# A change to a kernel

A Trainium2 kernel in raw Bass for eight cores. Each change is traced through the code before it is run; then its result is given, and at the end why.

## The inputs

From the reference program:

~~~python
D_MODEL = 1024
BATCH = 8
SEQ = 2048
DEPTH = 2
CHUNK = 128
A_GROUPS = 4
A_GROUP_DIM = 128
A_WIDTH = A_GROUPS * A_GROUP_DIM
B_HEADS = 4
B_HEAD_DIM = 64
B_VDIM = 2 * B_HEAD_DIM
B_WIDTH = B_HEADS * B_VDIM
Q_BLOCK = 128
C_WINDOWS = (2, 4, 8, 16)
C_GROUPS = len(C_WINDOWS)
C_GROUP_DIM = 128
C_WIDTH = C_GROUPS * C_GROUP_DIM
N_BRANCH = 3
BRANCH_WIDTH = 512
IN_A = 2 * A_WIDTH
IN_Q = B_HEADS * 2 * B_HEAD_DIM
IN_K = B_HEADS * 2 * B_HEAD_DIM
IN_V = B_WIDTH
IN_C = C_WIDTH
IN_G = N_BRANCH * D_MODEL
IN_TOTAL = IN_A + IN_Q + IN_K + IN_V + IN_C + IN_G
SPLITS = tuple(int(s) for s in np.cumsum([IN_A, IN_Q, IN_K, IN_V, IN_C]))
D_FF = -(-8 * D_MODEL // (3 * 256)) * 256
EPS = 1e-6
kernel_name = "hybrid_gated_gmlp_diffattn_pool_block"
def setup_inputs(seed: int = 0) -> dict:
    key = jax.random.key(seed)
    ks = jax.random.split(key, 24)
    f32 = jnp.float32
    nrm = lambda k, shape, scale: jax.random.normal(k, shape, f32) * scale
    gain = lambda k, shape: 1.0 + 0.05 * jax.random.normal(k, shape, f32)
    L = DEPTH
    return {
        "x": jax.random.normal(ks[0], (BATCH, SEQ, D_MODEL), f32),
        "norm_mix_pre": gain(ks[1], (L, D_MODEL)),
        "w_in": nrm(ks[2], (L, D_MODEL, IN_TOTAL), D_MODEL ** -0.5),
        "gmlp_norm_g": gain(ks[3], (L, A_WIDTH)),
        "gmlp_norm_b": nrm(ks[4], (L, A_WIDTH), 0.02),
        "gmlp_w_s": nrm(ks[5], (L, A_GROUPS, CHUNK, CHUNK), CHUNK ** -0.5),
        "gmlp_b_s": gain(ks[6], (L, A_GROUPS, CHUNK)),
        "lambda_q1": nrm(ks[7], (L, B_HEAD_DIM), 0.1),
        "lambda_k1": nrm(ks[8], (L, B_HEAD_DIM), 0.1),
        "lambda_q2": nrm(ks[9], (L, B_HEAD_DIM), 0.1),
        "lambda_k2": nrm(ks[10], (L, B_HEAD_DIM), 0.1),
        "diff_subln_g": gain(ks[11], (L, B_VDIM)),
        "pool_w": nrm(ks[12], (L, C_GROUPS, C_GROUP_DIM, C_GROUP_DIM), C_GROUP_DIM ** -0.5),
        "pool_scale": gain(ks[13], (L, C_WIDTH)),
        "w_branch": nrm(ks[14], (L, N_BRANCH, BRANCH_WIDTH, D_MODEL), BRANCH_WIDTH ** -0.5),
        "w_out": nrm(ks[15], (L, D_MODEL, D_MODEL), D_MODEL ** -0.5),
        "norm_mix_post": gain(ks[16], (L, D_MODEL)),
        "norm_ffn_pre": gain(ks[17], (L, D_MODEL)),
        "w_ffn_in": nrm(ks[18], (L, D_MODEL, 2 * D_FF), D_MODEL ** -0.5),
        "w_ffn_out": nrm(ks[19], (L, D_FF, D_MODEL), D_FF ** -0.5),
        "norm_ffn_post": gain(ks[20], (L, D_MODEL)),
    }
~~~

## The kernel

This version passes the check below. Parts that the changes do not touch are left out, as marked.

~~~python
import math
from contextlib import ExitStack
import numpy as np
import concourse.bass as bass
import concourse.mybir as mybir
from concourse.bass_utils import run_bass_kernel_spmd
F32 = mybir.dt.float32
BF16 = mybir.dt.bfloat16
AF = mybir.ActivationFunctionType
ALU = mybir.AluOpType
AX = mybir.AxisListType
D = 1024
# ... lines 13 to 15 left out
NSLOT = 4
SLOT = 2048
NXR = 3
RESERVE = 24.0
# ... lines 20 to 25 stand in the diff
RING = (5, 6, 7)
O_BANK = 4
def lambda_init_fn(layer_idx):
    return 0.8 - 0.6 * math.exp(-0.3 * layer_idx)
class Counts:
# ... lines 31 to 38 left out
        self.before = {}
        self.bank = {}
        self.last_in_bank = {}
        self.ring = list(RING)
    def inc(self, sem, key, by=1):
        self.n[sem] = self.n.get(sem, 0) + by
        self.at[sem, key] = self.n[sem]
        return self.sems[sem], by
    def ev(self, sem, key):
        if self.strict and (sem, key) not in self.at:
            raise KeyError((sem, key))
        return self.sems[sem], self.at.get((sem, key), 0)
    def take(self, key, bank=None, hold=False):
        if bank is None:
            bank = self.ring.pop(0)
            if not hold:
                self.ring.append(bank)
        self.before[key] = self.last_in_bank.get(bank)
        self.last_in_bank[bank] = key
        self.bank[key] = bank
# ... lines 59 to 63 left out
    def free(self, key):
        was = self.before[key]
        if was is None:
            return None, 0
        if was not in self.freed:
            if self.strict:
                raise KeyError(was)
            return None, 0
        return self.ev(*self.freed[was])
class Idle:
    def wait_ge(self, sem, value):
        return self
    def then_inc(self, sem, value=1):
        return self
    def matmul(self, *a, **k):
        return self
# ... lines 80 to 101 left out
    def dma_start(self, *a, **k):
        return self
# ... lines 104 to 109 left out
    def wait_ge(self, sem, value):
        if sem is None or value <= self.passed.get(sem.name, 0):
            return
        self.passed[sem.name] = value
        self.e.wait_ge(sem, value)
# ... lines 115 to 136 left out
class Order:
# ... lines 138 to 140 left out
    def __init__(self, first=None):
        self.first = first
# ... lines 143 to 147 left out
        self.order = {"act": [], "dve": [], "pool": [], "sp": []}
        self.free = {"act": 0.0, "dve": 0.0, "pool": 0.0, "sp": 0.0}
# ... lines 150 to 152 left out
        self.after = {}
# ... lines 154 to 163 left out
        self.evac = {}
        self.gating = 0
        self.xr = 0
        self.label = {}
        self.att = None
        self.by = {}
# ... lines 170 to 175 stand in the diff
        self.backlog[engine] += dur
        item = [engine, label, dur, urgent, self.n, mb, table, 0.0]
        missing = [x for x in needs if x not in self.done]
        for x in needs:
            if x in self.done:
                item[7] = max(item[7], self.done[x] + self.LAG)
        if missing:
            self.held[label] = [item, len(missing)]
            for x in missing:
                self.after.setdefault(x, []).append(label)
        else:
            self.able[engine].append(item)
        return label
# ... lines 189 to 199 left out
        for engine, items in self.able.items():
# ... lines 201 to 209 left out
        engine, label, dur, urgent, n, mb, table, ready = item
# ... lines 211 to 217 left out
        self.free[engine] = start + dur
# ... lines 219 to 230 left out
        while label not in self.done:
# ... lines 232 to 244 left out
    def item(self, label, dur, needs=(), frees=None, hold=False, held=False):
# ... lines 246 to 263 left out
    def event(self, label, dur, needs, frees, then=None):
# ... lines 265 to 287 left out
    def dense(self, label, dur, block, needs=(), frees=None, hold=False, held=False):
# ... lines 289 to 303 left out
    def force(self, *kinds):
        while any(e[0][0] in kinds for e in self.events):
            self.run_event(next(e for e in self.events if e[0][0] in kinds))
    def copy_out(self, key, engine=None):
        if engine is None:
            engine = min(("act", "dve"), key=lambda e: max(self.free[e], self.now) + self.backlog[e])
        self.evac[key] = engine + "_copy"
        return self.op(engine, ("ev", key), 0.62 if engine == "act" else 0.7, 0, [("pe", key)])
    def sums(self, kind, s, t, which, needs, then):
        label = ("SS", kind, s, t, which)
        rs = ("rs", kind, s, t, which)
# ... lines 315 to 318 left out
    def tail(self, kind, s, t, then_h):
        def summed():
            last = kind == "f" and STAGES[s - 1][0] == 1
            for oc in range(8):
                n = None
# ... lines 324 to 341 stand in the diff
    def h(self, kind, s, t):
        for oc in range(8):
            self.op("dve", ("h", kind, s, t, oc), 0.78, 1, [("rs", kind, s, t, "x")])
# ... lines 345 to 360 left out
    def qk_needs(self):
# ... lines 362 to 364 left out
        u, c, first, n, last = a["qk"][a["i"]]
# ... lines 366 to 381 left out
    def qk(self):
# ... lines 383 to 386 left out
        u, c, first, n, last = a["qk"][a["i"]]
# ... lines 388 to 390 left out
        label = ("qk", s, u, c)
        self.item(label, 0.06 + 0.5e-3 * n + (0.15 if last else 0.0), needs)
        was = unit_before(s, u)
        free = [("wk",) + was + ((len(key_chunks(STAGES[was[0]][1], was[1] // 4)) - 1),)] if was else []
        m = self.op("dve", ("max", s, u, c), 0.2 + 2.0e-3 * n + (0.25 if c and last else 0.0), 1, [("pe", label)] + free)
        was = part_before(s, u, c)
        free = [("pe", ("pv",) + was)] if was else []
        over = [("f",) + sums_before(s, u)] if sums_before(s, u) else []
        if last and c == 0:
            free = free + over
# ... lines 401 to 403 left out
        if last:
            need = [x]
            if c:
                need += over
                wd = self.op("pool", ("wd", s, u), 0.4, 1, [m])
                need.append(self.op("act", ("ee", s, u), 0.25, 1, [wd], table=("exp", "ln")))
            w = self.op("pool", ("w", s, u), 0.35 * c + 2.6 if c else 1.7, 1, need)
            nblk = H * 8 + qb + 1
# ... lines 412 to 418 stand in the diff
        need, u, r, nb, last = self.att["pv"][0]
        values = [("ev", ("V", s - 1 if STAGES[s][1] and k < 8 else s, k % 8)) for k in range(4 * r, 4 * r + nb)]
# ... lines 421 to 426 left out
        label = ("pv", s, u, r)
# ... lines 428 to 442 left out
    def proj(self, s, what, i, t):
        feature = what in ("K", "Q", "gu")
        key = (what, s, i, t) if feature else (what, s, i)
        t2 = t if feature else i // 4
        needs = [("h", "i", s, t2, 7) if s < 2 else ("h", "f", s - 1, t2, 7)]
        if not feature:
            self.use((s, what, 0), key)
            if self.first:
                needs.append(("load", self.place[s, what, 0]))
        self.dense(key, 8 * self.MM, (s, what, i // 2 if feature else 1), needs, ("ev" if what not in ("gu", "gv") else "gelu", key))
        return key
    def qkv(self, s, total):
# ... lines 455 to 486 stand in the diff
            if True:
                i = self.gating
                self.gating += 1
                need = [("h", "o", s - 1, t, 7)]
                G, U = ("FG", s, j, t), ("FU", s, j, t)
                th, gm, ga = ("th", G, i), ("gm", s, j, t, i), ("ga", s, j, t, i)
                self.label["t", i] = gm
                self.label["ga", s, j, t] = ga
                before = [self.label["t", i - 2]] if i >= 2 else []
                self.dense(G, 8 * self.MM, (s, "fin", j), need, gm)
                self.op("act", th, 0.62, 0, [("pe", G)] + before, table=("exp", "gelu"))
# ... lines 498 to 504 stand in the diff
            sc = ("sc", "f", s, t, oc)
            for p in range(2):
# ... lines 507 to 515 left out
    def gmlp_pool(self, s):
        for g in range(4):
# ... lines 518 to 524 stand in the diff
            g = self.op("act", ("gelu", key), 0.62, 0, [("pe", key)] + before, table=("gelu",))
# ... lines 526 to 532 stand in the diff
        def pp(ch):
            key = self.proj(s, "pp", ch, None)
            e = self.copy_out(key, "act")
# ... lines 536 to 545 left out
        for ch in range(1, 8):
# ... lines 547 to 551 left out
    def gate_group(self, s, dc, t, branch, G, B, blocks, done, needs):
# ... lines 553 to 555 left out
        before = [self.label["t", i - 2]] if i >= 2 else []
        th = ("th", G, i)
# ... lines 558 to 562 left out
    def norm_end(self, s, t):
        if s == 0:
            return "h", "i", 1, t, 7
        return ("xn", "f", s, t, 7, self.last_xn[s, t]) if s == 3 else ("h", "f", s, t, 7)
# ... lines 567 to 572 stand in the diff
                    G, B = ("G", s, dc, t, branch), ("B", s, dc, t, branch)
                    mg = ("mg", s, dc, t, branch, i)
                    def needs():
                        if dc == 0:
                            self.until_event(*([("mx", s, 4 * t + k) for k in range(4)] if branch == 0 else
                                               [("pm", s, 4 * t + k) for k in range(4)] + [("pw", s, g, t) for g in range(4)]))
                        return [("ya", s, 4 * t + 3)] if branch == 0 else [("ev", ("pw", s, g, t)) for g in range(4)]
                    th = self.gate_group(s, dc, t, branch, G, B, ((s, "G02", dc), (s, "B02", dc)), mg, needs)
                    self.op("dve", mg, 0.7, 0, [th, ("pe", B)] + [self.norm_end(s, t2) for t2 in range(2)] + ([("store", "f", s, t, oc) for oc in (1, 3, 5, 7)] if s and STAGES[s - 1][0] == 0 and branch == 0 else []))
                    if branch == 2:
                        self.op("dve", ("mac", s, dc, t, i), 0.7, 0.5, [mg])
                        self.label["t", i] = ("mac", s, dc, t, i)
    def until_event(self, *labels):
        for label in labels:
            for e in list(self.events):
# ... lines 588 to 618 stand in the diff
            sc = ("sc", "o", s, t, oc)
            self.dense(key, 8 * self.MM, self.pass_of(s, "out", oc // 2, t), [self.label["mc", s, 7, t]], sc)
            self.op("act", sc, 0.62, 0, [("pe", key)])
# ... lines 622 to 633 stand in the diff
            for m, block in enumerate(self.first.loads):
                needs = []
                if m >= NSLOT:
                    needs = [("pe", self.first.block_item[self.first.loads[m - NSLOT]])]
                elif m:
# ... lines 639 to 650 stand in the diff
                self.ffn_out(s)
            self.paused = True
            self.gmlp_pool(s)
# ... lines 654 to 661 stand in the diff
        self.force("SS")
        while True:
# ... lines 664 to 671 left out
    for what in ("K", "V", "Q", "pp", "gv", "gu"):
# ... lines 673 to 676 left out
    for oc in range(8):
        for p in range(2):
            names["fout", oc, p] = 1408
    for dc in range(8):
# ... lines 681 to 687 left out
def build_program():
    nc = bass.Bass("TRN2", target_bir_lowering=False)
    dt_in = lambda name, shape: nc.dram_tensor(name, shape, F32, kind="ExternalInput").ap()
    xTd = dt_in("xT", [4, 128, 8, 512])
# ... lines 692 to 702 left out
    outd = nc.dram_tensor("outT", [4, 128, 8, 512], F32, kind="ExternalOutput").ap()
    xmd = [nc.dram_tensor(f"xm{l}", [4, 128, 8, 512], F32).ap() for l in range(2)]
    x1d = nc.dram_tensor("x1", [4, 128, 8, 512], F32).ap()
    es = ExitStack()
    sb = lambda name, shape, dt: es.enter_context(nc.sbuf_tensor(name, shape, dt))
    KT = sb("KT", [128, 4, S_LEN], BF16)
    V = sb("V", [128, 16, 512], BF16)
    QY = sb("QY", [128, 4, 1024], BF16)
    HB = sb("HB", [128, 2, 8, 1024], BF16)
    R6 = sb("R6", [128, 22528], BF16)
    R7 = sb("R7", [128, 8, 1024], F32)
    WS = sb("WS", [128, NSLOT, SLOT], BF16)
    PB = sb("PB", [128, PLACES, 2, 512], BF16)
    XR = sb("XR", [128, NXR, 512], F32)
    TG = sb("TG", [128, 2, 512], F32)
    TM = sb("TM", [128, 2, 512], F32)
    YB = sb("YB", [128, 512], BF16)
    VN = sb("VN", [128, 2, 512], BF16)
# ... lines 721 to 730 left out
    wsT = sb("wsT_s", [128, 4, 128], BF16)
    wpl = sb("wpl", [128, 4, 128], BF16)
    rows = sb("rows", [1, 512], BF16)
    ones = sb("ones", [128, 128], BF16)
# ... lines 735 to 737 left out
    ps = es.enter_context(nc.psum_tensor("ps", [128, 8, 512], F32))
    names = [
        "pe_mm", "pe_half", "pe_ss", "pe_qk", "pe_pv", "pe_yt",
        "act_copy", "act_th", "act_sc", "act_sq", "act_rs", "act_exp", "act_ee", "act_oc", "act_y", "act_ye", "act_gelu", "act_lam",
# ... lines 742 to 749 stand in the diff
    ev, inc = C.ev, C.inc
    plan = Order(Order())
    order = plan.order
# ... lines 753 to 755 left out
    ub, yA, yC, pooled, mb = r6(0, 4), r6(8192, 4), r6(12288, 4), r6(16384, 4), r6(0, 8)
    zc = R6[:, 4096:8192].rearrange("p (c e) -> p c e", c=8)
    vall = R6[:, 20480:22528].bitcast(F32).rearrange("p (c e) -> p c e", c=2)
    xo0 = R6[:, 8192:16384].bitcast(F32).rearrange("p (c t) -> p c t", c=8)
    xo1 = R6[:, 16384:22528].bitcast(F32).rearrange("p (c t) -> p c t", c=6)
    gbc = TG
    lamb = TG[:].rearrange("p a b -> p (a b)")[:, 0:512].rearrange("p (l c) -> p l c", l=2)
    def bank(b):
        return ps[:, b, :]
# ... lines 765 to 772 left out
    def part(s, u, c, comp):
        first, n = key_chunks(STAGES[s][1], u // 4)[c]
        return PB[:, PART_AT[s, u, c] % PLACES, comp, 0:n]
    def tile_of(t):
        return slice(t * 512, (t + 1) * 512)
# ... lines 778 to 782 left out
        return X(s) if kind in ("o", "i") else Y(s)
    def over_rms(kind, t):
        return bank(t) if kind == "o" else TM[:, t, :]
    def tokens(kind, s, t):
        half = s if kind == "i" else STAGES[s if kind == "o" else s - 1][1]
        return half * 2 + t
    def layer(kind, s):
        return 0 if kind == "i" else STAGES[s if kind == "o" else s - 1][0]
# ... lines 791 to 797 left out
    def x_rows(dram, oc, tk, n=1):
        return dram[tk, :, oc:oc + n, :]
    def pool_program(e):
# ... lines 801 to 871 left out
        work = {"load": load, "wd": differences, "w": weights, "f": f, "rst": rst}
        g.wait_ge(*ev("dve_const", 0))
        for n, (name, *args) in enumerate(order["pool"]):
            work[name](*args)
            if n == NSLOT - 1:
                e.dma_start(out=ident[:], in_=identd).then_inc(*inc("IDENT", 0, 16))
                e.dma_start(out=mask[:], in_=maskd).then_inc(*inc("MASK", 0, 16))
                tables(0)
                e.dma_start(out=pm[:].rearrange("p a b -> p (a b)"), in_=pmd).then_inc(*inc("PM", 0, 16))
            if name == "rst" and args == [1, 7]:
                tables(1)
    def sp_program(e):
        p = Waits(e)
        def x0(half, t, oc):
            if half:
# ... lines 887 to 929 stand in the diff
            else:
                p.wait_ge(*ev("dve_lam", (1, "s2")))
# ... lines 932 to 945 stand in the diff
            pe.wait_ge(*ev(f"WS{plan.place[block] % NSLOT}", block))
        def group(key, pairs):
            b = C.take(key)
            pe.wait_ge(*C.free(key))
            for i, (lh, rh) in enumerate(pairs):
                mm = e.matmul(bank(b), lh, rh, start=i == 0, stop=i == len(pairs) - 1)
            mm.then_inc(*inc("pe_mm", key))
# ... lines 953 to 975 left out
        def ffn_out(s, oc, t, part):
# ... lines 977 to 979 left out
            if part == 0:
                pe.wait_ge(*ev("dve_ga", (s, 21, t)))
                C.take(key, hold=True)
                pe.wait_ge(*C.free(key))
# ... lines 984 to 999 left out
            group(("G", s, dc, t, i), [(w[:, kc, :], X(s)[:, kc, tile_of(t)]) for kc in range(8)])
        def branch(s, dc, t, i):
# ... lines 1002 to 1007 left out
            else:
                w = slot(block)[:, 0:1024].rearrange("p (i k c) -> p i k c", i=2, k=4)[:, i // 2]
                src = yC if i else yA
                if i == 0:
                    pe.wait_ge(*ev("dve_ya", (s, 4 * t + 3)))
                else:
                    for g in range(4):
                        key = ("pw", s, g, t)
                        pe.wait_ge(*ev(plan.evac[key], key))
            group(("B", s, dc, t, i), [(w[:, wc, :], src[:, wc, tile_of(t)]) for wc in range(4)])
        def out_proj(s, t, oc):
            block = plan.pass_of(s, "out", oc // 2, t)
            loaded(block)
            pe.wait_ge(*ev("dve_mc", (s, 7, t)))
            w = slot(block).rearrange("p (k c) -> p k c", k=8)
            fs = slice((oc % 2) * 128, (oc % 2 + 1) * 128)
            group(("O", s, t, oc), [(w[:, kc, fs], mb[:, kc, tile_of(t)]) for kc in range(8)])
        def sums(kind, s, t, which):
# ... lines 1026 to 1028 left out
            pe.wait_ge(*C.free(key))
            for c in range(8):
                mm = e.matmul(bank(C.bank[key]), ones[:], h_buffer(kind, s)[:, c, tile_of(t)], start=c == 0, stop=c == 7)
            mm.then_inc(*inc("pe_ss", key))
        def mix(s, ch):
            key = ("mx", s, ch)
            C.take(key)
# ... lines 1036 to 1048 stand in the diff
            half = STAGES[s][1]
            C.take(key)
            pe.wait_ge(*ev("PM", 0))
# ... lines 1052 to 1054 left out
            pe.wait_ge(*C.free(key))
            for g in range(4):
                gs = slice(g * 128, (g + 1) * 128)
                o = ps[:, C.bank[key], gs]
                if half == 0 and ch == 0:
                    mm = e.matmul(o, zc[:, 0, gs], pm[:, 8 + g, :], start=True, stop=True)
                else:
                    prev = zc[:, ch - 1, gs] if ch else carry[:, gs]
                    e.matmul(o, zc[:, ch, gs], pm[:, g, :], start=True, stop=False)
                    mm = e.matmul(o, prev, pm[:, 4 + g, :], start=False, stop=True)
            mm.then_inc(*inc("pe_mm", key))
        def pool_w(s, g, t):
            key = ("pw", s, g, t)
            C.take(key)
            pe.wait_ge(*ev("WPL", STAGES[s][0]))
            pe.wait_ge(*ev("act_copy", ("pm", s, 4 * t + 3)))
            pe.wait_ge(*C.free(key))
            e.matmul(bank(C.bank[key]), wpl[:, g, :], pooled[:, g, tile_of(t)], start=True, stop=True).then_inc(*inc("pe_mm", key))
        def qk(s, u, c):
# ... lines 1074 to 1081 left out
            pe.wait_ge(*ev(plan.evac[key], key))
            key = ("K", s - 1 if H and first < 1024 else s, h, first // 512 % 2)
            pe.wait_ge(*ev(plan.evac[key], key))
# ... lines 1085 to 1122 left out
        work = {
            "start": start, "SS": sums, "F": ffn_out, "G": gate, "B": branch, "O": out_proj, "mx": mix, "pm": pool_windows,
            "pw": pool_w, "qk": qk, "pv": pv, "yt": yt,
        }
# ... lines 1127 to 1136 left out
        what, s = key[0], key[1]
# ... lines 1138 to 1150 left out
        src = bank(C.bank[key])
        return src.rearrange("p (g t) -> p g t", g=4) if key[0] == "pm" else src
    def act_program(e):
        a = Waits(e)
        def run(sem, key, out, in_, func, scale=1.0, bias=0.0):
# ... lines 1156 to 1214 left out
        def ee(s, u):
            a.wait_ge(*ev("pool_wd", (s, u)))
            run("act_ee", (s, u), stat(s, u, 2), stat(s, u, 2), AF.Exp)
        def oc(s, qb):
            a.wait_ge(*ev("pe_pv", (s, qb * 4 + 3, (STAGES[s][1] * 8 + qb) // 4)))
# ... lines 1220 to 1232 left out
        def ye(s, qb):
            key = ("yt", s, qb)
            l = STAGES[s][0]
            a.wait_ge(*ev("pe_yt", (s, qb)))
# ... lines 1237 to 1242 stand in the diff
            if what == "gu":
                out = ub[:, i, tile_of(key[3])]
            else:
                out = vall[:, i % 2, :]
                if i >= 2:
# ... lines 1248 to 1254 stand in the diff
            if name == "exp" and first:
                first = False
# ... lines 1257 to 1259 left out
    def dve_program(e):
# ... lines 1261 to 1265 left out
        def spatial(l):
            d.wait_ge(*ev("WST", l))
            d.wait_ge(*ev("TRI", l))
            for g in range(4):
                tt("dve_ws", l if g == 3 else (l, g), wsT[:, g, :], wsT[:, g, :], VN[:, 0, 0:128], ALU.mult)
        def lambdas():
            for l in range(2):
# ... lines 1273 to 1277 left out
                e.reduce_sum(out=lamc[:, l, 2:3], in_=v[:, 0:64], axis=AX.X).then_inc(*inc("dve_lam", (l, "s1")))
                e.reduce_sum(out=lamc[:, l, 3:4], in_=v[:, 128:192], axis=AX.X).then_inc(*inc("dve_lam", (l, "s2")))
# ... lines 1280 to 1286 left out
        def evac(key):
            out, scale = copied(key)
            d.wait_ge(*ev("pe_mm", key))
# ... lines 1290 to 1300 left out
        def ga(s, j, t, i):
            key = ("FU", s, j, t)
            d.wait_ge(*ev("dve_gm", ("n", i)))
            d.wait_ge(*ev("pe_mm", key))
            tt("dve_ga", (s, j, t), aT[:, j, tile_of(t)], TM[:, i % 2, :], bank(C.bank[key]), ALU.mult)
            C.frees(key, "dve_ga", (s, j, t))
        def mg(s, dc, t, branch, i):
            key = ("B", s, dc, t, branch)
            d.wait_ge(*ev("act_th", ("G", s, dc, t, branch)))
            d.wait_ge(*ev("pe_mm", key))
            if branch == 0:
                out = R7[:, dc, tile_of(t)]
                if s and STAGES[s - 1][0] == 0:
                    d.wait_ge(*ev(f"ST{t}", ("f", s)))
                elif s:
                    d.wait_ge(*ev(f"OUT{t}", (s, 7)))
            else:
                out = TM[:, i % 2, :]
                for t2 in range(2):
                    if s == 3:
                        d.wait_ge(*ev("dve_xn", ("f", s, t2, 7)))
                    else:
                        d.wait_ge(*ev("dve_h", ("f", s, t2, 7) if s else ("i", 1, t2, 7)))
                if dc or t:
                    d.wait_ge(*ev("dve_mac", (s, dc, 0) if t else (s, dc - 1, 1)))
            stt("dve_gm", ("n", i), out, TG[:, i % 2, :], 1.0, bank(C.bank[key]), ALU.add, ALU.mult)
            C.frees(key, "dve_gm", ("n", i))
        def mac(s, dc, t, i):
            m = R7[:, dc, tile_of(t)]
            d.wait_ge(*ev("dve_gm", ("n", i)))
            tt("dve_mac", (s, dc, t), m, m, TM[:, i % 2, :], ALU.add)
        def mc(s, dc, t, i):
            key = ("B", s, dc, t, 1)
            d.wait_ge(*ev("act_th", ("G", s, dc, t, 1)))
            d.wait_ge(*ev("pe_mm", key))
# ... lines 1336 to 1343 left out
            d.wait_ge(*ev("dve_gm", ("n", i)))
            tt("dve_mc", (s, dc, t), mb[:, dc, tile_of(t)], TM[:, i % 2, :], R7[:, dc, tile_of(t)], ALU.add)
            C.at["dve_mc", ("n", i)] = C.at["dve_mc", (s, dc, t)]
        def row_max(s, u, c):
            first, n = key_chunks(STAGES[s][1], u // 4)[c]
# ... lines 1349 to 1351 left out
            if was:
                d.wait_ge(*ev("dve_w", was + (len(key_chunks(STAGES[was[0]][1], was[1] // 4)) - 1,)))
            e.tensor_reduce(out=stat(s, u, 0)[:, :, c], in_=ps[:, b:b + 2, 0:n], axis=AX.X, op=ALU.max, negate=True).then_inc(
                *inc("dve_max", (s, u, c)))
            if c and c == len(key_chunks(STAGES[s][1], u // 4)) - 1:
                d.wait_ge(*ev("dve_max", (s, u, c)))
                e.tensor_reduce(out=low(s, u), in_=stat(s, u, 0), axis=AX.X, op=ALU.min).then_inc(*inc("dve_max", (s, u, "all")))
# ... lines 1359 to 1372 left out
        def xn(kind, s, t, oc, n):
# ... lines 1374 to 1377 left out
            if kind == "f":
                res = XR[:, n % NXR, :]
# ... lines 1380 to 1392 stand in the diff
                C.at["dve_xn", ("n", n)] = C.at["dve_xn", (kind, s, t, oc)]
        def h(kind, s, t, oc):
# ... lines 1395 to 1404 left out
        def vn(s, ch):
            v = vall[:, ch % 2, :]
            d.wait_ge(*ev("GBC", s))
            d.wait_ge(*ev("dve_bn", (s, ch)))
            stt("dve_vn", (s, ch, "g"), v, v, gst[:, ch % 2, 6:7], gbc[:, 0, :], ALU.subtract, ALU.mult)
            d.wait_ge(*ev("dve_vn", (s, ch, "g")))
            d.wait_ge(*ev("pool_rst", (s, ch)))
            if ch >= 2:
                d.wait_ge(*ev("pe_mm", ("mx", s, ch - 2)))
            elif ch == 0:
                d.wait_ge(*ev("dve_ws", STAGES[s][0]))
            stt("dve_vn", (s, ch), VN[:, ch % 2, :], v, gst[:, ch % 2, 8:9], gbc[:, 1, :], ALU.mult, ALU.add)
        def ya(s, ch):
            key = ("mx", s, ch)
            d.wait_ge(*ev("pe_mm", key))
# ... lines 1420 to 1427 left out
        work = {
            "ev": evac, "gm": gm, "ga": ga, "mg": mg, "mac": mac, "mc": mc, "max": row_max, "wk": combine, "xn": xn, "h": h, "bn": bn, "vn": vn,
            "ya": ya, "carry": carry_over,
        }
# ... lines 1432 to 1460 left out
    C.strict = True
# ... lines 1462 to 1495 left out
        for what, c0 in (("K", 1536), ("Q", 1024), ("gu", 0)):
            for b in range(2):
                put((what, b), wi[:, :, c0 + 256 * b:c0 + 256 * (b + 1)])
        for what, c0 in (("V", 2048), ("gv", 512), ("pp", 2560)):
# ... lines 1500 to 1503 left out
        for oc in range(8):
            for p in range(2):
                put(("fout", oc, p), wfo[:, 11 * p:11 * p + 11, oc * 128:(oc + 1) * 128])
        for dc in range(8):
# ... lines 1508 to 1515 left out
def _pack(inputs):
    f = lambda a: np.ascontiguousarray(np.asarray(a, dtype=np.float32))
    L = 2
# ... lines 1519 to 1529 left out
    wsT = f(np.transpose(f(inputs["gmlp_w_s"]), (0, 3, 1, 2)).reshape(L, 128, 512))
# ... lines 1531 to 1548 left out
~~~

## The check

Each version is built for the chip and then run in the instruction-level simulator with its race detector on. The run must end, and the outputs must be finite and agree with the reference within bounds. A version can fail by a data race, a semaphore race, a deadlock, NaN or inf, wrong values, a read of memory that it has not written, or a refusal by the build. The simulator fills memory that was never written with NaN and refuses most reads of bytes that still belong to an earlier tile. The race detector takes semaphore waits and drains, with what follows from them, as order. Queue order serves between TensorE's matmuls and transposes, except in the row-tile case below; on another engine it does not order a compute instruction's write after an earlier compute instruction's read, whatever the distance. It also counts as data races, when nothing orders them, two engines on one PSUM bank and 32-partition quadrant, reads included; two matmuls from different row tiles of one tiling mode into one bank and quadrant; and two Pool instructions in which different Q7 cores both read or both write the same 16 partitions, the cores being counted from each operand's start partition. A wait on an engine's compute instruction covers its earlier compute instructions. Most reads of SBUF or PSUM bytes last written under another tensor's name are refused, padding included.

## Change 1, to the kernel above

~~~diff
--- before.py
+++ after.py
@@ -20,6 +20,7 @@
 NCOL = 40
 PLACES = 9
 UNITS = 4
+XO_STEP = (1, 2, 4, 5, 7, 8, 10, 11, 12)
 PACE = {"FG": 0.8, "FU": 0.8, "F": 1.35, "G": 0.7, "B": 0.7}
 C_WINDOWS = (2, 4, 8, 16)
 STAGES = [(0, 0), (0, 1), (1, 0), (1, 1)]
@@ -170,6 +171,7 @@
         self.stall = 0.0
         self.xr_before = {}
         self.last_xn = {}
+        self.merging = {}
         self.build()
     def op(self, engine, label, dur, urgent, needs, mb=None, table=None):
         self.n += 1
@@ -324,18 +326,18 @@
                 if kind == "f":
                     n = self.xr
                     self.xr += 1
-                    x = self.op("sp", ("xr", s, t, oc, n), 0.1, 1, [self.label["xn", n - NXR]] if n >= NXR else [], mb=0.25)
+                    x = self.op("act", ("xr", s, t, oc, n), 0.45, 1, [self.label["xn", n - NXR]] if n >= NXR else [], mb=0.33)
                     self.label["xn", n] = ("xn", kind, s, t, oc, n)
                     self.last_xn[s, t] = n
                 else:
-                    x = ("xo", s, 0 if t == 0 else 1 if oc < 6 else oc - 4)
+                    x = ("xo", s, oc // 2 if t == 0 else 4 + oc // 2 if oc < 6 else 1 + oc)
                 self.op("dve", ("xn", kind, s, t, oc, n), 1.5, 1, [("rs", kind, s, t, "p"), x])
                 if then_h:
                     self.op("act", ("sqx", kind, s, t, oc), 0.65, 1, [("xn", kind, s, t, oc, n)])
                 if oc % 2 and not last:
-                    self.op("sp", ("store", kind, s, t, oc), 0.1, 2, [("xn", kind, s, t, oc, n)], mb=0.5)
+                    self.op("act", ("store", kind, s, t, oc), 0.45, 2, [("xn", kind, s, t, oc, n)], mb=0.65)
                 elif last and oc % 2:
-                    self.op("sp", ("out", s, t, oc), 0.1, 1, [("xn", kind, s, t, oc, n)], mb=0.5)
+                    self.op("act", ("out", s, t, oc), 0.45, 1, [("xn", kind, s, t, oc, n)], mb=0.65)
             if then_h:
                 self.sums(kind, s, t, "x", [("sqx", kind, s, t, oc) for oc in range(8)], lambda: self.h(kind, s, t))
         self.sums(kind, s, t, "p", [("sq", kind, s, t, oc) for oc in range(8)], summed)
@@ -412,7 +414,7 @@
             for r in range(c + 1):
                 nb = min(4, nblk - 4 * r)
                 p = self.op("dve", ("wk", s, u, r), 0.12 + 0.16 * nb + (0.07 + 0.07 * nb if c else 0.0), 2, [w])
-                t = self.op("sp", ("tp", s, u, r), 1.25, 0, [p], mb=0.13)
+                t = self.op("sp", ("tp", s, u, r), 1.3, 0, [p], mb=0.26)
                 a["pv"].append((t, u, r, nb, r == c))
     def pv_needs(self):
         s = self.att["s"]
@@ -455,32 +457,24 @@
         kq = lambda what, g, t, of=s: self.copy_out(self.proj(of, what, g, t))
         v = lambda ch, of=s: self.copy_out(self.proj(of, "V", ch, None))
         if s == 0:
-            for g in range(4):
-                kq("K", g, 0)
-            for ch in range(4):
-                v(ch)
-            for g in range(4):
-                kq("K", g, 1)
-        elif s > 1:
-            for g in range(4):
-                for t in range(2):
-                    kq("K", g, t)
-        for g in range(4):
             for t in range(2):
-                kq("Q", g, t)
+                for what in ("K", "Q"):
+                    for g in range(4):
+                        kq(what, g, t)
+        else:
+            for what in ("K", "Q") if s > 1 else ("Q",):
+                for g in range(4):
+                    for t in range(2):
+                        kq(what, g, t)
         self.attention(s, total)
+        if s == 0:
+            self.load_gbc(s)
         self.paused = False
-        if s != 1:
-            for ch in range(4 if s == 0 else 0, 8):
-                v(ch)
+        for ch in range(8):
+            v(ch)
         if s == 0:
             self.first_norm(1, 0)
             self.first_norm(1, 1)
-            for g in range(4):
-                for t in range(2):
-                    kq("K", g, t, 1)
-            for ch in range(8):
-                v(ch, 1)
     def ffn_in(self, s):
         first = 4 if s == 4 else 0
         for j, t in [(j, t) for t in range(2) for j in range(first)] + [(j, t) for j in range(first, 22) for t in range(2)]:
@@ -498,7 +492,11 @@
                 self.op("dve", gm, 0.7, 0, [th])
                 self.dense(U, 8 * self.MM, (s, "fin", j), need, ga)
                 self.op("dve", ga, 0.7, 0, [gm, ("pe", U)])
+    def load_gbc(self, s):
+        self.op("sp", ("gbc", s), 0.5, 1, [self.label["t", self.gating - 1]] if s else [("w", 0, 0)], mb=0.6)
     def ffn_out(self, s):
+        if s < 4:
+            self.load_gbc(s)
         both = 8 if s < 4 else 3
         order = [(oc, t) for oc in range(both) for t in range(2)] + [(oc, t) for t in range(2) for oc in range(both, 8)]
         for oc, t in order:
@@ -518,7 +516,6 @@
             for t in range(2):
                 key = self.proj(s, "gu", g, t)
                 self.op("act", ("gelu", key), 0.62, 0, [("pe", key)], table=("gelu",))
-        gbc = self.op("sp", ("gbc", s), 0.1, 0, [self.label["t", self.gating - 1]] if s else [], mb=0.5)
         def gv(ch):
             key = self.proj(s, "gv", ch, None)
             before = [("vn", s, ch - 2)] if ch >= 2 else []
@@ -526,7 +523,7 @@
             b = self.op("dve", ("bn", s, ch), 1.0, 0.5, [g])
             r = self.op("pool", ("rst", s, ch), 1.6, 0, [b])
             before = [("pe", ("mx", s, ch - 2))] if ch >= 2 else []
-            v = self.op("dve", ("vn", s, ch), 1.6, 0.5, [r, gbc] + before)
+            v = self.op("dve", ("vn", s, ch), 1.6, 0.5, [r, ("gbc", s)] + before)
             mx = ("mx", s, ch)
             ya = ("ya", s, ch)
             self.event(mx, 0.9, [v], ya, lambda: self.op("dve", ya, 0.7, 0, [("pe", mx), ("gelu", ("gu", s, 3, 1))]))
@@ -567,6 +564,10 @@
     def gates(self, s):
         self.force("SS")
         for dc in range(8):
+            if s == 0 and dc in (3, 6):
+                for g in (0, 1) if dc == 3 else (2, 3):
+                    for t in range(2):
+                        self.copy_out(self.proj(1, "K", g, t))
             for t in range(2):
                 for branch in (0, 2):
                     i = self.gating
@@ -588,31 +589,27 @@
                 if e[0] == label:
                     self.run_event(e)
     def merge(self, s):
-        xo = [("pe", ("B", s, 7, 1, 2))]
         self.xr_before[s] = self.xr
-        self.op("sp", ("xo", s, 0), 0.1, 1, xo, mb=2.0)
-        self.op("sp", ("xo", s, 1), 0.1, 1, xo, mb=1.5)
-        self.op("sp", ("xo", s, 2), 0.1, 1, xo, mb=0.25)
-        self.op("sp", ("xo", s, 3), 0.1, 1, xo, mb=0.25)
-        if s == 3:
-            order = [(dc, t) for t in range(2) for dc in range(8)]
-        else:
+        self.merging[s] = []
+        if True:
             order = [(4 * g + k, t) for g in range(2) for t in range(2) for k in range(4)]
         for n, (dc, t) in enumerate(order):
             if n == 4:
                 self.finish_attention()
                 self.paused = True
-            if s == 3 and n == 8:
-                self.out_proj(s, 0)
             block = self.pass_of(s, "C", dc, t)
             i = self.gating
             G, B = ("G", s, dc, t, 1), ("B", s, dc, t, 1)
             mc = ("mc", s, dc, t, i)
             th = self.gate_group(s, dc, t, 1, G, B, (block, block), mc, lambda: [("ye", s, 4 * t + 3)])
+            self.merging[s].append(G)
+            for k in range(9):
+                if n == XO_STEP[k]:
+                    self.op("act", ("xo", s, k), 0.45, 2, [("pe", G)], mb=0.65 if k < 7 else 0.33)
             self.op("dve", mc, 1.5, 0, [th, ("pe", B)])
             self.label["mc", s, dc, t] = mc
     def pass_of(self, s, what, i, t):
-        return (s, what, i, t) if s == 3 else (s, what, i)
+        return (s, what, i)
     def out_proj(self, s, t):
         for oc in range(8):
             key = ("O", s, t, oc)
@@ -622,12 +619,13 @@
             self.op("act", ("sq", "o", s, t, oc), 0.65, 1, [sc])
             if oc == 7:
                 self.tail("o", s, t, True)
+    def load_x(self, half, t):
+        before = [("h", "i", half - 1, t, 7)] if half else []
+        for c in range(4):
+            self.op("sp", ("x0", half, t, c), 0.75, 0, before, mb=0.65)
     def first_norm(self, half, t):
-        before = [("h", "i", half - 1, t, 7)] if half else []
         for oc in range(8):
-            if oc % 2 == 0:
-                x = self.op("sp", ("x0", half, t, oc // 2), 0.1, 0 if half == 0 else 3, before, mb=0.5)
-            self.op("act", ("sqx", "i", half, t, oc), 0.65, 1, [x])
+            self.op("act", ("sqx", "i", half, t, oc), 0.65, 1 + half, [("x0", half, t, oc // 2)])
         self.sums("i", half, t, "x", [("sqx", "i", half, t, oc) for oc in range(8)], lambda: self.h("i", half, t))
     def build(self):
         if self.first:
@@ -639,12 +637,15 @@
                     needs = [("x0", 0, 0, 2)]
                 self.op("pool", ("load", m), 0.56, -1, needs, mb=BLOCKS[block_name(block)][1] / 2048.0)
         self.pe.append(("start",))
+        for half in range(2):
+            for t in range(2):
+                self.load_x(half, t)
         self.first_norm(0, 0)
+        self.force("SS")
         self.first_norm(0, 1)
-        self.force("SS")
         for s in range(4):
             ffn = 88 * 8 * PACE["FG"] + 16 * 22 * PACE["F"] if s else 0.0
-            projections = 20 if s == 0 else 0 if s == 1 else 8
+            projections = 16 if s == 0 else 8
             self.qkv(s, (ffn + 8 * projections + (16 * 24 + 4 * 12) * PACE["G"]) * self.MM)
             if s:
                 self.ffn_in(s)
@@ -654,8 +655,7 @@
             self.paused = False
             self.gates(s)
             self.merge(s)
-            if s < 3:
-                self.out_proj(s, 0)
+            self.out_proj(s, 0)
             self.out_proj(s, 1)
         self.ffn_in(4)
         self.ffn_out(4)
@@ -742,8 +742,8 @@
         "dve_const", "dve_copy", "dve_max", "dve_w", "dve_gm", "dve_ga", "dve_mac", "dve_mc", "dve_xn", "dve_h", "dve_bn",
         "dve_vn", "dve_ya", "dve_lam", "dve_ws", "dve_carry",
         "pool_f", "pool_wd", "pool_w", "pool_rst",
-        "XO0", "XO1", "XO2", "XO3", "ST0", "ST1", "OUT0", "OUT1", "COLS", "GBC", "LAM0", "LAM1", "TRI", "IDENT", "MASK", "PM", "WST", "WPL", "ROWS",
-    ] + [f"WS{i}" for i in range(NSLOT)] + [f"XR{i}" for i in range(NXR)] + [f"TP{i}" for i in range(PLACES)] + [f"X{t}{c}" for t in range(2) for c in range(4)]
+        "ST0", "ST1", "OUT0", "OUT1", "COLS", "GBC", "LAM0", "LAM1", "TRI", "IDENT", "MASK", "PM", "WST", "WPL", "ROWS",
+    ] + [f"WS{i}" for i in range(NSLOT)] + [f"XR{i}" for i in range(NXR)] + [f"TP{i}" for i in range(PLACES)] + [f"XO{k}" for k in range(9)] + [f"X{t}{c}" for t in range(2) for c in range(4)]
     sems = {n: es.enter_context(nc.semaphore(n)) for n in names}
     es.enter_context(nc.allow_low_precision("bf16 matmul operands, fp32 accumulation"))
     C = Counts(sems)
@@ -887,43 +887,11 @@
                 p.wait_ge(*ev("dve_h", ("i", 0, t, 7)))
             e.dma_start(out=R7[:, 2 * oc:2 * oc + 2, tile_of(t)], in_=x_rows(xTd, 2 * oc, tokens("i", half, t), 2)).then_inc(
                 *inc(f"X{t}{oc}", half, 16))
-        def xr(s, t, oc, n):
-            if n >= NXR:
-                p.wait_ge(*ev("dve_xn", ("n", n - NXR)))
-            p.wait_ge(*ev("dve_xn", ("o", s - 1, 1, 7)))
-            p.wait_ge(*ev(f"ST{t}", ("o", s - 1)))
-            src = x_rows(xmd[layer("f", s)], oc, tokens("f", s, t))
-            e.dma_start(out=XR[:, n % NXR, :], in_=src[:, 0, :]).then_inc(*inc(f"XR{n % NXR}", n, 16))
-        def xo(s, k):
-            l, half = STAGES[s]
-            p.wait_ge(*ev("pe_mm", ("B", s, 7, 1, 2)))
-            p.wait_ge(*ev("dve_vn", (s, 7)))
-            if l:
-                p.wait_ge(*ev("ST0", ("f", 1 + half)))
-                p.wait_ge(*ev("ST1", ("f", 1 + half)))
-            src = x1d if l else xTd
-            if k == 0:
-                e.dma_start(out=xo0, in_=src[tokens("o", s, 0)]).then_inc(*inc("XO0", s, 16))
-            elif k == 1:
-                e.dma_start(out=xo1, in_=src[tokens("o", s, 1), :, 0:6, :]).then_inc(*inc("XO1", s, 16))
-            else:
-                if s and plan.xr_before[s]:
-                    p.wait_ge(*ev("dve_xn", ("n", plan.xr_before[s] - 1)))
-                e.dma_start(out=XR[:, k - 2, :], in_=src[tokens("o", s, 1), :, 4 + k, :]).then_inc(*inc(f"XO{k}", s, 16))
         def tp(s, u, c):
             first, n = key_chunks(STAGES[s][1], u // 4)[c]
             p.wait_ge(*ev("dve_w", (s, u, c)))
             e.dma_start_transpose(out=part(s, u, c, 1).rearrange("p (k q) -> p k q", q=128), in_=part(s, u, c, 0)).then_inc(
                 *inc(f"TP{PART_AT[s, u, c] % PLACES}", (s, u, c), 16))
-        def store(kind, s, t, oc):
-            p.wait_ge(*ev("dve_xn", (kind, s, t, oc)))
-            dst = xmd[layer(kind, s)] if kind == "o" else x1d
-            e.dma_start(out=x_rows(dst, oc - 1, tokens(kind, s, t), 2), in_=R7[:, oc - 1:oc + 1, tile_of(t)]).then_inc(
-                *inc(f"ST{t}", (kind, s), 16))
-        def out(s, t, oc):
-            p.wait_ge(*ev("dve_xn", ("f", s, t, oc)))
-            e.dma_start(out=x_rows(outd, oc - 1, tokens("f", s, t), 2), in_=R7[:, oc - 1:oc + 1, tile_of(t)]).then_inc(
-                *inc(f"OUT{t}", (s, oc), 16))
         def gbc_load(s):
             if s:
                 p.wait_ge(*ev("dve_gm", (s, 21, 1)))
@@ -932,14 +900,15 @@
             l = STAGES[s][0]
             e.dma_start(out=gbc[:].rearrange("p a b -> p (a b)"), in_=bcd[l:l + 1, :].partition_broadcast(128)).then_inc(*inc("GBC", s, 16))
         e.dma_start(out=cols[:], in_=colsd).then_inc(*inc("COLS", 0, 16))
-        work = {"x0": x0, "xr": xr, "xo": xo, "tp": tp, "store": store, "out": out, "gbc": gbc_load}
+        work = {"x0": x0, "tp": tp, "gbc": gbc_load}
         for n, (name, *args) in enumerate(order["sp"]):
             work[name](*args)
-            if n == 7:
+            if name == "x0" and args == [0, 1, 3]:
                 for l in range(2):
                     e.dma_start(out=lamb[:, l, :], in_=lamd[l:l + 1, :].partition_broadcast(128)).then_inc(*inc(f"LAM{l}", 0, 16))
-        p.wait_ge(*ev("OUT0", (4, 7)))
-        p.wait_ge(*ev("OUT1", (4, 7)))
+        for t in range(2):
+            for oc in (1, 3, 5, 7):
+                p.wait_ge(*ev(f"OUT{t}", (4, oc)))
     def pe_program(e):
         pe = Waits(e)
         def loaded(block):
@@ -1036,13 +1005,12 @@
             l = STAGES[s][0]
             pe.wait_ge(*ev("dve_ws", l))
             pe.wait_ge(*ev("ROWS", l))
+            pe.wait_ge(*C.free(key))
+            e.matmul(bank(C.bank[key]), ones[0:1, :], rows[0:1, :], start=True, stop=False)
             pe.wait_ge(*ev("dve_vn", (s, ch)))
-            pe.wait_ge(*C.free(key))
             for g in range(4):
                 gs = slice(g * 128, (g + 1) * 128)
-                o = ps[:, C.bank[key], gs]
-                e.matmul(o, VN[:, ch % 2, gs], wsT[:, g, :], start=True, stop=False)
-                mm = e.matmul(o, ones[0:1, :], rows[0:1, gs], start=False, stop=True)
+                mm = e.matmul(ps[:, C.bank[key], gs], VN[:, ch % 2, gs], wsT[:, g, :], start=False, stop=g == 3)
             mm.then_inc(*inc("pe_mm", key))
         def pool_windows(s, ch):
             key = ("pm", s, ch)
@@ -1237,6 +1205,40 @@
             run("act_ye", (s, qb), QY[:, :, qb * 128:(qb + 1) * 128], bank(C.bank[key]).rearrange("p (h q) -> p h q", h=4), AF.Copy,
                 subc[:, l:l + 1])
             C.frees(key, "act_ye", (s, qb))
+        def xr(s, t, oc, n):
+            if n >= NXR:
+                a.wait_ge(*ev("dve_xn", ("n", n - NXR)))
+            a.wait_ge(*ev("dve_xn", ("o", s - 1, 1, 7)))
+            a.wait_ge(*ev(f"ST{t}", ("o", s - 1)))
+            src = x_rows(xmd[layer("f", s)], oc, tokens("f", s, t))
+            e.dma_start(out=XR[:, n % NXR, :], in_=src[:, 0, :]).then_inc(*inc(f"XR{n % NXR}", n, 16))
+        def xo(s, k):
+            l, half = STAGES[s]
+            a.wait_ge(*ev("pe_mm", ("B", s, 7, 1, 2)))
+            a.wait_ge(*ev("dve_vn", (s, 7)))
+            a.wait_ge(*ev("pe_mm", plan.merging[s][XO_STEP[k]]))
+            if l:
+                a.wait_ge(*ev("ST0", ("f", 1 + half)))
+                a.wait_ge(*ev("ST1", ("f", 1 + half)))
+            src = x1d if l else xTd
+            if k < 4:
+                out, x = xo0[:, 2 * k:2 * k + 2, :], x_rows(src, 2 * k, tokens("o", s, 0), 2)
+            elif k < 7:
+                out, x = xo1[:, 2 * k - 8:2 * k - 6, :], x_rows(src, 2 * k - 8, tokens("o", s, 1), 2)
+            else:
+                if s and plan.xr_before[s]:
+                    a.wait_ge(*ev("dve_xn", ("n", plan.xr_before[s] - 1)))
+                out, x = XR[:, k - 7, :], src[tokens("o", s, 1), :, k - 1, :]
+            e.dma_start(out=out, in_=x).then_inc(*inc(f"XO{k}", s, 16))
+        def store(kind, s, t, oc):
+            a.wait_ge(*ev("dve_xn", (kind, s, t, oc)))
+            dst = xmd[layer(kind, s)] if kind == "o" else x1d
+            e.dma_start(out=x_rows(dst, oc - 1, tokens(kind, s, t), 2), in_=R7[:, oc - 1:oc + 1, tile_of(t)]).then_inc(
+                *inc(f"ST{t}", (kind, s), 16))
+        def out(s, t, oc):
+            a.wait_ge(*ev("dve_xn", ("f", s, t, oc)))
+            e.dma_start(out=x_rows(outd, oc - 1, tokens("f", s, t), 2), in_=R7[:, oc - 1:oc + 1, tile_of(t)]).then_inc(
+                *inc(f"OUT{t}", (s, oc), 16))
         def gelu(key):
             what, s, i = key[0:3]
             a.wait_ge(*ev("pe_mm", key))
@@ -1248,7 +1250,7 @@
                     a.wait_ge(*ev("dve_vn", (s, i - 2)))
             run("act_gelu", key, out, bank(C.bank[key]), AF.Gelu)
             C.frees(key, "act_gelu", key)
-        work = {"ev": evac, "th": th, "sc": sc, "sq": sq, "sqx": sqx, "rs": rs, "exp": exp, "ee": ee, "oc": oc, "y": y, "ye": ye, "gelu": gelu}
+        work = {"ev": evac, "th": th, "sc": sc, "sq": sq, "sqx": sqx, "rs": rs, "exp": exp, "ee": ee, "oc": oc, "y": y, "ye": ye, "gelu": gelu, "xr": xr, "xo": xo, "store": store, "out": out}
         a.wait_ge(*ev("dve_const", "sub"))
         first = True
         for name, *args in order["act"]:
@@ -1380,13 +1382,13 @@
                 d.wait_ge(*ev(f"XR{n % NXR}", n))
             elif t == 0:
                 res = xo0[:, oc, :]
-                d.wait_ge(*ev("XO0", s))
+                d.wait_ge(*ev(f"XO{oc // 2}", s))
             elif oc < 6:
                 res = xo1[:, oc, :]
-                d.wait_ge(*ev("XO1", s))
+                d.wait_ge(*ev(f"XO{4 + oc // 2}", s))
             else:
                 res = XR[:, oc - 6, :]
-                d.wait_ge(*ev(f"XO{oc - 4}", s))
+                d.wait_ge(*ev(f"XO{1 + oc}", s))
             d.wait_ge(*ev("dve_xn", (kind, s, t, oc, "f")))
             tt("dve_xn", (kind, s, t, oc), x, x, res, ALU.add)
             if kind == "f":
~~~

### Trace

1. The hunks in order.
 - `XO_STEP` is new: nine indices into the sixteen merge steps.
 - `self.merging` is a new dict.
 - In `tail`, `xr`, `store` and `out` move from "sp" to "act", and the `xo` label becomes one of nine.
 - The `tp` cost changes.
 - `qkv` is reordered: K and Q before attention, V after it. K of stage 1 moves into `gates(0)`, V of stage 1 into `qkv(1)`.
 - `load_gbc` is queued earlier (TG, GBC).
 - `merge` splits xo into nine loads (R6, XR) and gives stage 3 the common order; `pass_of` drops its `t`.
 - `load_x` queues the four x0 groups first.
 - Semaphores XO0 to XO8 replace XO0 to XO3.
 - `sp_program` loses four workers, and its closing waits become a loop over OUT0 and OUT1.
 - `mix` issues one 512-column bias matmul first.
 - `act_program` gains the four workers; `xn` waits the new XO names.

2. XO indices. For t = 0 and oc = 0, 3, 7 the label is 0, 1, 3, and `xo` fills `xo0[:, 2k:2k+2]`. For t = 1, oc = 0 gives 4, oc = 5 gives 6, and k = 6 fills `xo1[:, 4:6]`. For oc = 6 and 7, `1 + oc` gives 7 and 8. The load takes source row `k - 1` = 6 and 7 into XR slots 0 and 1, which `xn` reads as `XR[:, oc - 6]`. The waits `XO{oc // 2}`, `XO{4 + oc // 2}` and `XO{1 + oc}` match. Each semaphore carries one DMA per stage, so the shared-count problem does not arise here.

3. Is R6 free when xo lands? xo0 covers elements 8192 to 16383, where yA and yC live; xo1 covers 16384 to 22527, where pooled and vall live. yA and yC are read by branch 0 and 2 matmuls, the last being `("B", s, 7, 1, 2)`, which `xo` waits. vall is covered by `dve_vn (s, 7)`. mb is elements 0 to 8191 and does not overlap. `plan.merging[s][XO_STEP[k]]` reaches index 12, and G is appended in each of the sixteen merge steps, so the list has sixteen entries. The key equals the one that `group(("G", s, dc, t, i), ...)` increments. Closed.

4. XR reuse. xo 7 and 8 wait `dve_xn ("n", xr_before - 1)`, which covers every earlier reader on DVE. A later `xr` waits `dve_xn ("o", s - 1, 1, 7)`, after the reads of slots 0 and 1. Closed.

5. ST counts. Each (kind, s) makes four stores per t on `ST{t}`. The key `(kind, s)` is overwritten at each store, so `ev` gives the total: 64 for ("o", 0), 128 for the next group. `xr` waits the "o" total before the "f" stores that depend on it; `mg` waits the ("f", s) total before R7 is rewritten. These waits ask for whole groups. Closed.

6. Can ACT block itself? `xr` on ACT waits stores issued by the same engine. Stores have urgency 2 and `xr` 1, but `xr` is queued at `ffn_out`, a full `ffn_in` after the "o" stores became ready. `mg` of stage 3 waits `OUT{t} (3, 7)` without an `out` label in its needs; the plan puts `gmlp_pool(3)` between `ffn_out(3)` and the gates. The picking lines are left out, so this stays a small risk.

7. `mix`. The bias has `ones[0:1, :]` as a K = 1 stationary operand and `rows[0:1, :]` as 512 moving columns, exactly one 2 KiB bank. `start=True` clears that bank's written-bits and sets them on all 512 columns over 128 partitions. The four `start=False` matmuls then add on disjoint 128-column slices. The Trainium skill's PSUM page states just this rule of overwrite and add. The value is the same sum as before, and `C.free(key)` now precedes the first write. Closed.

8. GBC. TG holds lamb first. The lambda loads follow x0 `[0, 1, 3]`, queued ahead of `gbc` because that op needs `("w", 0, 0)`. The stage-0 load waits `dve_lam (1, "s2")`, and later loads wait `dve_gm (s, 21, 1)`, the last user of TG in `ffn_in`. `ffn_out` has no gate. Closed.

9. Does moving K and V of stage 1 remove an order on R7? `mg` for (0, 0, 0, branch 0) writes `R7[:, 0, tile 0]`, which `h("i", 1, 0, 0)` reads on DVE, with no direct wait. Its `pe_mm` wait on B reaches PE's `dve_ya (0, 3)`, which covers DVE instructions issued before that ya. The half-1 norm is queued before `gmlp_pool`, so h probably precedes ya. The next `mg` on branch 2 waits `dve_h ("i", 1, t2, 7)` directly. The actual place of h depends on picking lines left out: possible, not shown.

10. x0 of half 1 overwrites R7 after `dve_h ("i", 0, t, 7)`; h follows the square sums, so ACT's reads are covered too. KT and V for stage 1 use their own halves, and `qk` waits `plan.evac` for K. Stage 3 asks for blocks without `t` through the same `pass_of` on both sides. Closed.

11. The closing loop on SP: `for oc in (1, 3, 5, 7): p.wait_ge(*ev(f"OUT{t}", (4, oc)))`. `out` runs for s = 3 and s = 4, four times per t, each with `inc(f"OUT{t}", (s, oc), 16)`. Taking the queued order, OUT0 counts 16, 32, 48, 64 for s = 3 and 80, 96, 112, 128 for s = 4. The old code waited only (4, 7), value 128, the total. The new code waits 80, then 96, 112 and 128; `Waits` skips none, since each exceeds `passed`.

12. Can different increments meet the wait for 80? The base of 64 is settled, because `mg` of stage 3 waited it. `out(4, t, 3)` waits only `dve_xn ("f", 4, t, 3)`, and nothing makes it wait for completion of the DMA of oc = 1. Both may be in flight, as may oc = 5 and 7. Does the common ACT queue order them? The Trainium skill's DMA page says that completion is not FIFO per issuing engine, and that with two DMAs in flight on one semaphore the later one's early engine increments can fill the count. So 80 can be reached with sixteen increments drawn from oc = 1 and 3 in a mix. The waits for 96 and 112 have the same fault; only 128 is determinate. Another issue order only permutes the values; the four keys still include three partial counts.

13. Is it harmless because 128 follows? For the data, yes: the outputs have all landed after the last wait. The check, however, counts a wait that different increments can meet as a failure in itself. The rest of the code gives each such DMA its own name (X{t}{c}, LAM0 and LAM1, XO0 to XO8) or waits for a group total.

14. Weighing. The partial waits on OUT0 and OUT1 exist on every schedule and are printed in full. The R7 order in step 9 and the ACT order in step 6 are only possible and rest on unseen lines. Values and written-bits look right. The forecast is a semaphore race at SP's closing waits. The remaining doubt is whether the detector takes DMAs of one queue as ordered for their increments.

Verdict before the run: it fails with a semaphore race (chance of passing: 30 in 100).

### Result

The version failed with a data race.

~~~text
RaceCondition: Single-core race (core 0)
WRITE(R7) without proper synchronization with prior op READ(R7) that updates ST0 to 80, but this WRITE only waited on ST0 >= 64. The prior op is SDMA packets on HWDGE queue of Activation (qActDynamicHW) engines 0,1,2,3,4,5,6,7,8,9,10,11,12,13,14,15 (#33 on engine 0).
Prior Instruction I-15665 : ACT DMACopy out=[dt.float32@x1_set:[[4096, 128], [512, 2], [1, 512]]] in=[dt.float32@R7_set:[[8192, 128], [1024, 2], [1, 512]]] queue=qActDynamicHW mode=Copy oob_is_err=True cce_op=AluOpType.bypass single_packet=False ant_dge_precooked=True  update:S[ST0]+=16
Current Instruction I-20185 : DVE TensorTensor out=[dt.float32@R7_set:[[8192, 128], [1, 512]]] in=[dt.float32@R7_set:[[8192, 128], [1, 512]], dt.float32@TM_set+512:[[1024, 128], [1, 512]]] op=AluOpType.add  update:S[dve_mac]++1
~~~

## Trying a fix

No step found this. I-15665 is store ("f", 1, 0, 1), now on ACT, reading R7 chunk 0 and taking ST0 from 64 to 80. I-20185 is mac(1, 0, 0). Branch 0's mg waits for ("f", 1), ST0 = 128, and writes that chunk first; a mac behind it would inherit 128. The message shows only 64. In `gates`, only branch 0 needs the stores and mac needs only the branch-2 mg, so the later, urgency-2 stores likely let mac be placed before branch 0's mg. Mac must need both mg ops, and wait for both `dve_gm` keys, since their order may swap. Waiting for ST0 in mac would leave the sum wrong. Stage 3 likewise lacks its `out` needs, and OUT keys such as (3, 7) assume issue order. Step 12's partial OUT waits also become totals.

~~~diff
--- before.py
+++ after.py
@@ -580,7 +580,7 @@
                         return [("ya", s, 4 * t + 3)] if branch == 0 else [("ev", ("pw", s, g, t)) for g in range(4)]
                     th = self.gate_group(s, dc, t, branch, G, B, ((s, "G02", dc), (s, "B02", dc)), mg, needs)
-                    self.op("dve", mg, 0.7, 0, [th, ("pe", B)] + [self.norm_end(s, t2) for t2 in range(2)] + ([("store", "f", s, t, oc) for oc in (1, 3, 5, 7)] if s and STAGES[s - 1][0] == 0 and branch == 0 else []))
+                    self.op("dve", mg, 0.7, 0, [th, ("pe", B)] + [self.norm_end(s, t2) for t2 in range(2)] + ([("store", "f", s, t, oc) if STAGES[s - 1][0] == 0 else ("out", s, t, oc) for oc in (1, 3, 5, 7)] if s and branch == 0 else []))
                     if branch == 2:
-                        self.op("dve", ("mac", s, dc, t, i), 0.7, 0.5, [mg])
+                        self.op("dve", ("mac", s, dc, t, i), 0.7, 0.5, [mg, ("mg", s, dc, t, 0, i - 1)])
                         self.label["t", i] = ("mac", s, dc, t, i)
     def until_event(self, *labels):
@@ -908,6 +908,5 @@
                     e.dma_start(out=lamb[:, l, :], in_=lamd[l:l + 1, :].partition_broadcast(128)).then_inc(*inc(f"LAM{l}", 0, 16))
         for t in range(2):
-            for oc in (1, 3, 5, 7):
-                p.wait_ge(*ev(f"OUT{t}", (4, oc)))
+            p.wait_ge(*ev(f"OUT{t}", 4))
     def pe_program(e):
         pe = Waits(e)
@@ -1240,4 +1239,5 @@
             e.dma_start(out=x_rows(outd, oc - 1, tokens("f", s, t), 2), in_=R7[:, oc - 1:oc + 1, tile_of(t)]).then_inc(
                 *inc(f"OUT{t}", (s, oc), 16))
+            C.at[f"OUT{t}", s] = C.at[f"OUT{t}", (s, oc)]
         def gelu(key):
             what, s, i = key[0:3]
@@ -1316,5 +1316,5 @@
                     d.wait_ge(*ev(f"ST{t}", ("f", s)))
                 elif s:
-                    d.wait_ge(*ev(f"OUT{t}", (s, 7)))
+                    d.wait_ge(*ev(f"OUT{t}", s))
             else:
                 out = TM[:, i % 2, :]
@@ -1330,4 +1330,5 @@
         def mac(s, dc, t, i):
             m = R7[:, dc, tile_of(t)]
+            d.wait_ge(*ev("dve_gm", ("n", i - 1)))
             d.wait_ge(*ev("dve_gm", ("n", i)))
             tt("dve_mac", (s, dc, t), m, m, TM[:, i % 2, :], ALU.add)
~~~

Mac now follows branch 0's write and therefore its ST0 wait of 128, and the added `dve_gm` wait orders the read of R7. OUT waits become 64 and 128 totals, with no uncounted increment racing them. The new needs change the schedule, which could expose a scheduler cycle or another missing edge. The label index i - 1 rests on `gate_group` raising `gating` once per group, which is likely. Later stages have not yet been checked by a run. Chance of passing: 72 in 100.

The patched version passed the check.

Together with the message's 64, the pass bears out the placing of `mac` before branch 0's `mg`; the plan's picking lines are left out. The patch cures the fault: the plan and DVE now both order `mac` behind that write. It gives up only the plan's freedom to place branch 2's add first, and holds stage 3's branch 0 for its `out` ops. `i - 1` rests on left-out `gate_group` lines. The OUT hunks were not tested alone, nor was a chip run. The run found no fault at step 9's R7 write; a direct `dve_h` wait there would only make that order plain in the code.

## Why change 1 failed

The deciding rule comes from the message and the code: a write to R7 needs a wait that covers the DMA's read, whichever op makes the write. Before the change, the stores on "sp" cost 0.1, so branch 0 likely came first by plan timing; no need of `mac` ensured it. A chip would be harmed by the code's own order: the late `mg` overwrites R7 and drops branch 2's term, and x1 may be stored corrupted.

The trace in hindsight. Step 5 went wrong. It closed ST on "`mg` waits the ("f", s) total before R7 is rewritten", but `mac` rewrites R7 too. Step 9 left its own point open, and it did not visit `mac` either. Step 14 therefore forecast a semaphore race where the run reported a data race. The printed `self.op("dve", ("mac", s, dc, t, i), 0.7, 0.5, [mg])`, beside store needs given for `branch == 0` only, showed the missing edge.

Steps 11 to 13 count the OUT waits correctly, and the DMA page supports that 80, 96 and 112 can be met by mixed increments. The patched version no longer has this fault: SP waits only the stage-4 total on each of OUT0 and OUT1. Whether the checker would have raised it alone was not run. On a chip the final wait for 128 still covered the outputs.

To carry over. When a change moves DMAs that a plan's ops depend on to another engine, check every op that rewrites the buffer they read, accumulating ones included. Each needs its own wait, or must itself be ordered, in the plan and by a wait, behind a writer that has one.
